# A change to a kernel

A Trainium2 kernel in raw Bass. Each change is traced through the code before it is run; then its result is given, and at the end why.

## The inputs

From the reference program:

~~~python
D_MODEL = 1024
BATCH = 1
SEQ = 256
DEPTH = 1
CHUNK = 64
Q_BLOCK = 128
RWKV_WIDTH = D_MODEL // 2
RWKV_HEAD = 64
RWKV_HEADS = RWKV_WIDTH // RWKV_HEAD
DECAY_LORA = 64
AAA_LORA = 64
GATE_LORA = 128
DIFF_WIDTH = D_MODEL - RWKV_WIDTH
DIFF_HEAD = 64
DIFF_HEADS = DIFF_WIDTH // (2 * DIFF_HEAD)
MEM_LEN = 256
XATTN_HEADS = 4
XATTN_HEAD = D_MODEL // XATTN_HEADS
N_EXPERTS = 32
TOP_K = 4
D_FF = D_MODEL
SWIGLU_LIMIT = 7.0
SWIGLU_ALPHA = 1.702
MOE_BLOCK = 256
NORM_EPS = 1e-5
GN_EPS = 64e-5
RWKV_COL_SIZES = (RWKV_WIDTH, RWKV_WIDTH, RWKV_WIDTH, DECAY_LORA, AAA_LORA, GATE_LORA)
SHIFT_COLS = sum(RWKV_COL_SIZES)
IN_COLS = SHIFT_COLS + 3 * DIFF_WIDTH
kernel_name = "hybrid_rwkv7_diffattn_moe_block"
_drawn_inputs = setup_inputs
def setup_inputs(seed: int = 0) -> dict:
    key = jax.random.key(seed)
    ks = iter(jax.random.split(key, 40))
    L, D, E, F = DEPTH, D_MODEL, N_EXPERTS, D_FF
    nrm = lambda shape, s: jax.random.normal(next(ks), shape, jnp.float32) * s
    ratio = jnp.linspace(0.0, 1.0, RWKV_WIDTH, dtype=jnp.float32)
    return {
        "x": nrm((BATCH, SEQ, D), 1.0),
        "mem": nrm((BATCH, MEM_LEN, D), 1.0),
        "norm1_g": 1.0 + nrm((L, D), 0.02),
        "w_in": nrm((L, D, IN_COLS), D ** -0.5),
        "mu_shift": jax.random.uniform(next(ks), (L, SHIFT_COLS), jnp.float32),
        "w0": (-6.5 + 5.0 * ratio ** 0.9)[None, :] + nrm((L, RWKV_WIDTH), 0.1),
        "w2": nrm((L, DECAY_LORA, RWKV_WIDTH), 0.1 * DECAY_LORA ** -0.5),
        "a0": nrm((L, RWKV_WIDTH), 0.1),
        "a2": nrm((L, AAA_LORA, RWKV_WIDTH), AAA_LORA ** -0.5),
        "g2": nrm((L, GATE_LORA, RWKV_WIDTH), GATE_LORA ** -0.5),
        "k_k": 0.85 + nrm((L, RWKV_WIDTH), 0.02),
        "k_a": 1.0 + nrm((L, RWKV_WIDTH), 0.02),
        "r_k": nrm((L, RWKV_HEADS, RWKV_HEAD), 0.1),
        "lnx_g": 1.0 + nrm((L, RWKV_WIDTH), 0.02),
        "lnx_b": nrm((L, RWKV_WIDTH), 0.02),
        "lam_q1": nrm((L, DIFF_HEAD), 0.1),
        "lam_k1": nrm((L, DIFF_HEAD), 0.1),
        "lam_q2": nrm((L, DIFF_HEAD), 0.1),
        "lam_k2": nrm((L, DIFF_HEAD), 0.1),
        "subln_g": 1.0 + nrm((L, 2 * DIFF_HEAD), 0.02),
        "w_out": nrm((L, D, D), D ** -0.5),
        "norm2_g": 1.0 + nrm((L, D), 0.02),
        "mem_norm_g": 1.0 + nrm((L, D), 0.02),
        "wq_x": nrm((L, D, D), D ** -0.5),
        "wkv_x": nrm((L, D, 2 * D), D ** -0.5),
        "wo_x": nrm((L, D, D), D ** -0.5),
        "norm3_g": 1.0 + nrm((L, D), 0.02),
        "router_w": nrm((L, D, E), D ** -0.5),
        "router_b": nrm((L, E), 0.01),
        "moe_w1": nrm((L, E, D, 2 * F), D ** -0.5),
        "moe_b1": nrm((L, E, 2 * F), 0.01),
        "moe_w2": nrm((L, E, F, D), F ** -0.5),
        "moe_b2": nrm((L, E, D), 0.01),
        "final_g": 1.0 + nrm((D,), 0.02),
    }
def setup_inputs(seed=0):
    import zlib
    import numpy as np
    out = dict(_drawn_inputs(seed))
    spreads = {}
    factors = {'w2': 4.234,
     'k_k': 4.781,
     'k_a': 2.906,
     'lnx_g': 2.67,
     'norm2_g': 5.141,
     'mem_norm_g': 4.244,
     'moe_b1': 38.543,
     'moe_b2': 44.625,
     'final_g': 8.089,
     'norm3_g': 3.971,
     'router_b': 8.0}
    for name, (base, spread) in spreads.items():
        noise = np.random.default_rng([zlib.crc32(name.encode()), seed]).standard_normal(out[name].shape)
        drawn = base * np.exp(spread * noise) if base else spread * noise
        out[name] = __import__('jax').numpy.asarray(drawn.astype(out[name].dtype))
    for name, factor in factors.items():
        out[name] = (out[name] * factor).astype(out[name].dtype)
    return out
~~~

## The kernel

This version passes the check below. Parts that the changes do not touch are left out, as marked.

~~~python
import itertools
from contextlib import ExitStack
# ... lines 3 to 8 stand in the diff
ACT = mybir.ActivationFunctionType
AX = mybir.AxisListType
P = 128
T = 256
NT = T // P
D = 1024
KC = D // P
# ... lines 16 to 18 left out
HD = 64
# ... lines 20 to 22 left out
E = 32
# ... lines 24 to 28 left out
EPS = 1e-5
GN_EPS = 64e-5
LAMBDA_INIT = 0.8 - 0.6
XSCALE = (D // XH) ** -0.5
# ... lines 33 to 38 left out
SLOTS = 5
PER = 3
UNITS_ALL = PER * E
TURN = 5
SPLIT = (5, 7)
WCOL = 256
BLK = 64
# ... lines 46 to 60 left out
def program(nc, a, out):
    with ExitStack() as ctx:
        def sb(name, shape, dt=F32):
            return ctx.enter_context(nc.sbuf_tensor(name, shape, dt))
        sems = {}
        def sem(name):
            if name not in sems:
                sems[name] = ctx.enter_context(nc.semaphore(name))
            return sems[name]
# ... lines 70 to 72 left out
        ps = ctx.enter_context(nc.psum_tensor("ps", [P, 8, 512], F32))
        def cut(at, *shape):
            n = 1
            for s in shape:
                n *= s
            assert at + n <= NF
            v = arena[:, at:at + n]
            if len(shape) == 2:
                v = v.rearrange("p (a b) -> p a b", a=shape[0])
            if len(shape) == 3:
                v = v.rearrange("p (a b c) -> p a b c", a=shape[0], b=shape[1])
            if len(shape) == 4:
                v = v.rearrange("p (a b c d) -> p a b c d", a=shape[0], b=shape[1], c=shape[2])
            return v
# ... lines 87 to 99 left out
        H0, XT0, E0, P0, AR0, BT0, KT0, BK0, GT0, QD0 = 0, 2048, 4096, 11264, 14848, 16896, 17920, 18944, 20992, 22016
# ... lines 101 to 158 left out
        xe, xeT, gg, sg, ll, yy = (cut(M0 + 512 * n, 512) for n in range(6))
        ac, acT = sg, gg
        sel = cut(M0 + 3072, NT, BLK)
        selg = cut(M0 + 3200, NT, P)
        GT = cut(M0 + 3456, T)
# ... lines 164 to 167 left out
        fing = cut(M0 + 4480, D)
        flat = lambda v: v.rearrange("p a b -> p (a b)")
        units = [flat(ring[:, 4 * u:4 * u + 4, :]) for u in range(3)] + [cut(XT0, UNIT), cut(BT0, UNIT)]
        ident = sb("ident", [P, P])
        masks = sb("masks", [P, 4, P])
# ... lines 173 to 188 left out
        st = sb("st", [P, 64])
# ... lines 190 to 203 left out
        def chunk(label, bank=None):
# ... lines 205 to 247 left out
        for nm in ("z2", "z3"):
# ... lines 249 to 306 left out
        def begin(pe, name):
# ... lines 308 to 310 left out
            return ps[:, b, :]
        def done(ins, name):
            ins.then_inc(filled[where[name][0]], 1)
        def product(eng, name):
            b, k = where[name]
            eng.wait_ge(filled[b], k)
            return ps[:, b, :]
        def drain(ins, name):
            ins.then_inc(drained[where[name][0]], 1)
        def taken(eng, name):
            b, k = where[name]
            eng.wait_ge(drained[b], k)
        landed = [sem(f"slot{s}_landed") for s in range(PRE)]
        unit_landed = [sem(f"unit{u}_landed") for u in range(SLOTS)]
        uses = [len(range(u, UNITS_ALL, SLOTS)) for u in range(SLOTS)]
        eused = sem("expert_units_used")
# ... lines 327 to 330 left out
        def rows_dma(eng, rows):
            for name, n in rows:
# ... lines 333 to 337 left out
        def _(sp):
            for i in range(NT):
                sp.dma_start(h[:, i, :], a["x"][0, i * P:(i + 1) * P, :]).then_inc(sem(f"x{i}_in"), 16)
            rows_dma(sp, ROWS[7:])
            w1v, w2v = a["moe_w1"], a["moe_w2"]
            H = UNIT // 2
            def unit(n, half=None):
                e, t = n // PER, n % PER
                src, dst = (w1v[e, t] if t < 2 else w2v[e]), units[n % SLOTS]
                return (dst, src) if half is None else (dst[:, half * H:(half + 1) * H], src[:, half * H:(half + 1) * H])
            def load(n, half=None):
                sp.dma_start(*unit(n, half)).then_inc(unit_landed[n % SLOTS], 16)
            def released(n, half=1):
                e, t = n // PER, n % PER
                if t == 0:
                    sp.wait_ge(eused, 3 * e + half + 1)
                elif half == 0:
                    sp.wait_ge(eused, 3 * e + t + 1)
                else:
                    sp.wait_ge(sem("hid_filled" if t == 1 else "yy_filled"), e + 1)
            early = [1, 4]
            for n, (w, c0) in enumerate(PRE_CHUNKS.values()):
                if n >= PRE:
                    product(sp, ORDER[n - PRE])
                sp.dma_start(ring[:, n % PRE, :].rearrange("p (k n) -> p k n", k=KC),
                             mats[w][:, c0:c0 + WCOL].rearrange("(k p) n -> p k n", p=P)).then_inc(landed[n % PRE], 16)
                if n == 1:
                    sp.dma_start(memN[:, :, :], a["mem"][0].rearrange("(i p) d -> p i d", p=P)).then_inc(sem("mem_in"), 16)
                if n == 2:
                    sp.dma_start(lora[0:64, :], a["w2"][0]).then_inc(sem("lora_in"), 16)
                    sp.dma_start(lora[64:128, :], a["a2"][0]).then_inc(sem("lora_in"), 16)
                    sp.dma_start(g2s[:, :], a["g2"][0]).then_inc(sem("lora_in"), 16)
                    sp.dma_start(rws[:, :, :], a["router_w"][0].rearrange("(k p) e -> p k e", p=P)).then_inc(sem("router_in"), 16)
                    sp.dma_start(rbs[:, :], a["router_b"].to_broadcast([P, E])).then_inc(sem("router_in"), 16)
                    for m, name in enumerate(("lam_q1", "lam_k1", "lam_q2", "lam_k2")):
                        sp.dma_start(lamv[:, m, :], a[name].to_broadcast([P, HD])).then_inc(sem("lam_in"), 16)
                if n >= ORDER.index("out0") + PRE and early:
                    if n == ORDER.index("out0") + PRE:
                        sp.wait_ge(sem("mixers_through"), 1)
                        sp.wait_ge(sem("yT_ready"), NT)
                    load(early.pop(0))
            assert not early
            sp.wait_ge(sem("yy_ready"), 1)
            for c in range(2):
                sp.dma_start(yy[c * BLK:c * BLK + E, :], a["moe_b2"][0][:, c * 512:(c + 1) * 512]).then_inc(sem("b2_in"), 16)
            sp.wait_ge(sem("cross_through"), 1)
            load(2)
            product(sp, "kv7")
            product(sp, "wo2")
            product(sp, "wo3")
            load(0)
            for g in range(4):
                sp.dma_start(b1a[g * E:(g + 1) * E, :], a["moe_b1"][0][:, g * 512:(g + 1) * 512]).then_inc(sem("b1_in"), 16)
# ... lines 391 to 397 stand in the diff
                    released(n - SLOTS, 1)
                    sp.dma_start(*unit(n, 1)).then_inc(sem(f"unit{n}_rest_landed"), 16)
# ... lines 400 to 427 stand in the diff
        @block.gpsimd
        def _(pool):
            g = nc.gpsimd
            n = [0]
            def link(ins):
                n[0] += 1
                ins.then_inc(sem("pool_step"), 1)
                pool.wait_ge(sem("pool_step"), n[0])
            link(g.memset(ident[:, :], 0.0))
            link(g.affine_select(out=ident[:, :], in_=ident[:, :], compare_op=ALU.not_equal, fill=1.0, base=0,
# ... lines 438 to 447 left out
            link(g.memset(masks[:, :, :], 1.0))
            for m in range(4):
                v = masks[:, m, :].rearrange("p (c t) -> p c t", t=CH)
# ... lines 451 to 454 left out
                if m:
                    w = masks[:, m, :]
# ... lines 457 to 472 left out
            hv = hselT[:, :, :].rearrange("p j (q c) -> p j q c", q=2)
            link(g.affine_select(out=hv, in_=hv, compare_op=ALU.not_equal, fill=1.0, base=0,
# ... lines 475 to 488 left out
        def _(act):
            s = nc.scalar
            n = [0]
            def link(ins):
                n[0] += 1
                ins.then_inc(sem("act_step"), 1)
                act.wait_ge(sem("act_step"), n[0])
            rows_dma(act, ROWS[0:7])
            def sumsq(src, col):
                for i in range(NT):
                    link(s.activation(squares[:, :], src[:, i, :], ACT.Square, accum_out=st[:, col + i:col + i + 1]))
                act.sem_inc(sem("stat_ready"), 1)
            act.wait_ge(sem("ones_ready"), 1)
            link(s.activation(st[:, 63:64], ones[:, 0:1], ACT.Square))
            for i in range(NT):
                act.wait_ge(sem(f"x{i}_in"), 16)
                link(s.activation(squares[:, :], h[:, i, :], ACT.Square, accum_out=st[:, 2 + i:3 + i]))
# ... lines 506 to 508 left out
            def copy(dst, name, view=None):
                src = product(act, name)
                drain(s.activation(dst, view(src) if view else src, ACT.Copy), name)
            two = lambda v: v.rearrange("p (a b) -> p a b", a=2)
            def unshifted(m):
                src = two(product(act, f"in{m}"))
                for q in range(2):
                    j = 2 * m + q
                    s.activation(pT[:, j, :], src[:, q, :], ACT.Identity, scale=mu1[:, j:j + 1]).then_inc(sem("unshifted_ready"), 1)
# ... lines 518 to 522 left out
            s.activation(pT[:, 13, :], pT[:, 13, :], ACT.Tanh, scale=0.5).then_inc(sem("gd_tanh_ready"), 1)
# ... lines 524 to 544 left out
            s.activation(t1[:, :, :], cs[:, :, :], ACT.Exp, scale=-1.0).then_inc(sem("exp_ready"), 1)
# ... lines 546 to 580 left out
            def exps(u):
# ... lines 582 to 586 left out
                for c in range(2):
                    src = ps[:, where[f"sc{u}{c}"][0], :]
                    for m, hh in enumerate(heads):
                        col = 8 * u + 4 * c + m
                        ins = s.activation(soft[u][:, c, m * w:(m + 1) * w], src[:, m * w:(m + 1) * w], ACT.Exp, scale=DSCALE,
                                           bias=dst_[:, col:col + 1], accum_out=dst_[:, 32 + col:33 + col])
# ... lines 593 to 595 left out
                    taken(act, f"sc{u}{c}")
                act.sem_inc(sem("dexp_ready"), 1)
            def head_outputs(u):
# ... lines 599 to 601 left out
                taken(act, f"od{u}")
                for hh in heads:
                    link(s.activation(osq[:, :], odn[:, i, hh * P:(hh + 1) * P], ACT.Square,
                                      accum_out=st[:, 8 + 4 * i + hh:9 + 4 * i + hh]))
# ... lines 606 to 612 left out
            taken(act, "bo1")
# ... lines 614 to 627 left out
            for i in range(NT):
                for hh in range(DH):
                    link(s.activation(odn[:, i, hh * P:(hh + 1) * P], odn[:, i, hh * P:(hh + 1) * P], ACT.Copy,
                                      scale=st[:, 8 + 4 * i + hh:9 + 4 * i + hh]))
# ... lines 632 to 635 left out
            for i in range(NT):
                o = product(act, f"odT{i}")
                drain(s.activation(xT[:, NP:KC, i * P:(i + 1) * P], four(o), ACT.Copy, scale=lam[:, 5:6]), f"odT{i}")
            act.wait_ge(sem("centred_ready"), 1)
            for hh in range(NH):
                link(s.activation(osq[:, 0:HD], Yn[:, 0, hh * HD:(hh + 1) * HD], ACT.Square, accum_out=st[:, 16 + hh:17 + hh]))
# ... lines 642 to 646 left out
            for j in range(NP):
                r = ROW["lnx_g"] + j
                ins = s.activation(xT[:, j, P:T], o[:, j, :], ACT.Identity, scale=prm[:, r:r + 1], bias=prm[:, r + 4:r + 5])
# ... lines 650 to 652 left out
            act.wait_ge(sem("h_ready"), 1)
# ... lines 654 to 657 left out
            for m in range(XH // 2):
                for i in range(NT):
                    act.wait_ge(sem("xmax_ready"), 2 * m + i + 1)
                    src = two(ps[:, where[f"xs{m}{i}"][0], :])
                    for q in range(2):
                        col = 4 * m + 2 * i + q
                        ins = s.activation(px[m][:, i, q, :], src[:, q, :], ACT.Exp, scale=st[:, 36 + i:37 + i], bias=xst[:, col:col + 1],
                                           accum_out=xst[:, 8 + col:9 + col])
                        if q == 0:
                            link(ins)
                    drain(ins, f"xs{m}{i}")
            copy(vm[:, :, 3 * WCOL:4 * WCOL], "kv7", two)
            for m in range(XH // 2):
                for q in range(2):
# ... lines 672 to 705 stand in the diff
            def weights(label):
                n = ORDER.index(label)
                pe.wait_ge(landed[n % PRE], 16 * (n // PRE + 1))
                return ring[:, n % PRE, :].rearrange("p (k n) -> p k n", k=KC)
            def turned_parts(label, src):
                w = weights(label)
                o = begin(pe, label)
                for q in range(2):
                    for k in range(KC):
                        ins = t.matmul(o[:, q * T:(q + 1) * T], w[:, k, q * P:(q + 1) * P], src[:, k, :],
                                       start=(k == 0), stop=(k == KC - 1))
                        if k == KC // 2 - 1:
                            yield
                    if q == 0:
                        yield
                done(ins, label)
                yield
            def turned(label, src):
                for _ in turned_parts(label, src):
# ... lines 725 to 734 left out
            def turn4(name, srcs):
                o = begin(pe, name)
                for q, v in enumerate(srcs):
                    ins = t.transpose(o[:, q * P:(q + 1) * P], v, ident[:, :])
# ... lines 739 to 751 left out
            done(t.transpose(o[:, 0:NROWS], prow[:, :], ident[0:NROWS, 0:NROWS]), "prm")
            for q in range(4):
                taken(pe, f"xT{q}")
# ... lines 755 to 769 left out
            for m in range(2):
                for nm, lo, hi, lw_, rhs in (("lw", 0, 64, lora, 12), ("la", 64, 128, lora, 12), ("lg", 0, 128, g2s, 13)):
                    o = begin(pe, f"{nm}{m}")
# ... lines 773 to 775 left out
                    done(ins, f"{nm}{m}")
# ... lines 777 to 786 left out
            for i in range(NT):
                tok = slice(i * P, (i + 1) * P)
                oL = [begin(pe, f"L{i}{q}") for q in range(2)]
                for hh in range(NH):
                    j, q = hh // 2, hh % 2
                    rows = slice(q * HD, (q + 1) * HD)
# ... lines 793 to 804 left out
            def chunk_products(i):
                tok = slice(i * P, (i + 1) * P)
                for hh in range(NH):
                    j, q = hh // 2, hh % 2
                    rows = slice(q * HD, (q + 1) * HD)
# ... lines 810 to 823 left out
            def scores(u):
# ... lines 825 to 827 left out
                for m, hh in enumerate(heads):
                    for c in range(2):
                        rows = slice(c * HD, (c + 1) * HD)
# ... lines 831 to 913 left out
            for i in range(NT):
                oy = [begin(pe, f"Y{i}{q}") for q in range(2)]
                for c in range(4 * i, 4 * i + 4):
# ... lines 917 to 920 left out
                    if 0 < c < NCH - 1:
                        taken(pe, f"PP{c}")
                        o = [begin(pe, f"S{c}{q}") for q in range(2)]
                        for j in range(NP):
                            for q in range(2):
                                rows = slice(q * HD, (q + 1) * HD)
# ... lines 927 to 932 left out
                    for j in range(NP):
                        for q in range(2):
                            rows = slice(q * HD, (q + 1) * HD)
                            ins = t.matmul(oy[q][r, j * HD:(j + 1) * HD], RhT[rows, j, c * CH:(c + 1) * CH], St[rows, c, j, :],
# ... lines 937 to 939 left out
            for _ in filler:
# ... lines 941 to 951 left out
            for i in range(NT):
                taken(pe, f"odT{i}")
# ... lines 954 to 961 left out
            for q in range(4):
                taken(pe, f"h1T{q}")
            for m in range(4):
                turned(f"wq{m}", x2T)
            for m in range(4):
                taken(pe, f"wq{m}")
                taken(pe, f"kv{m}")
# ... lines 969 to 977 left out
            for m in range(4, 8):
                taken(pe, f"kv{m}")
# ... lines 980 to 983 left out
            for m in range(XH // 2):
                for i in range(NT):
                    taken(pe, f"xp{m}{i}")
# ... lines 987 to 993 left out
            for m in range(XH // 2):
                for q in range(2):
                    taken(pe, f"xo{m}{q}")
# ... lines 997 to 1004 left out
            def router(q):
                for i in range(NT):
                    taken(pe, f"h2T{2 * i + q}")
                for i in range(NT):
                    for k in range(4 * q, 4 * q + 4):
                        ins = t.matmul(logits[i][:, 0:E], x3T[:, k, i * P:(i + 1) * P], rws[:, k, :], start=(k == 0),
                                       stop=(k == KC - 1))
                    if q:
                        done(ins, f"logit{i}")
            router(0)
# ... lines 1015 to 1020 stand in the diff
            t.matmul(o[:, E:2 * E], tri[:, :], mask[:, 1, :], start=True, stop=False)
            t.matmul(o[:, E:2 * E], ones[:, :], mask[:, 0, :], start=False, stop=True)
            t.matmul(o[0:1, 2 * E:3 * E], ones[:, 0:1], mask[:, 0, :], start=True, stop=False)
            done(t.matmul(o[0:1, 2 * E:3 * E], ones[:, 0:1], mask[:, 1, :], start=False, stop=True), "pos")
            def gather():
                for i in range(NT):
                    for c in range(2):
                        ins = t.matmul(ps[c * BLK:(c + 1) * BLK, 6, :], sel[:, i, :], h[:, i, c * 512:(c + 1) * 512],
                                       start=(i == 0), stop=(i == NT - 1), skip_group_check=True)
                ins.then_inc(sem("xe_filled"), 1)
            def gather_turn():
                for m in range(4):
                    ins = t.transpose(ps[:, 6, m * P:(m + 1) * P], xe[:, m * P:(m + 1) * P], ident[:, :])
                ins.then_inc(sem("xeT_filled"), 1)
            def gate_turn():
                for i in range(NT):
                    ins = t.transpose(ps[:, 7, i * P:(i + 1) * P], selg[:, i, :], ident[:, :])
                ins.then_inc(sem("GT_filled"), 1)
            def scatter():
                for i in range(NT):
                    for c in range(2):
                        rows = slice(c * BLK, (c + 1) * BLK)
                        ins = t.matmul(ps[:, 2 * i + c, :], GT[rows, i * P:(i + 1) * P], yy[rows, :], start=False, stop=False,
                                       skip_group_check=True)
                ins.then_inc(sem("scattered"), 1)
            for nm in ("xp10", "xp11", "logit0", "pos"):
                taken(pe, nm)
            pe.wait_ge(sem("sel_ready"), 2)
            gather()
            pe.wait_ge(sem("gates_ready"), 1)
            o = begin(pe, "gateT")
            for i in range(NT):
                ins = t.transpose(o[:, i * P:(i + 1) * P], selg[:, i, :], ident[:, :])
            done(ins, "gateT")
            pe.wait_ge(sem("xe_ready"), 1)
            gather_turn()
            pe.wait_ge(sem("npass_ready"), 1)
            np_ = pe.value_load(npass[0:1, 0:1], min_val=1, max_val=PASSES)
# ... lines 1059 to 1065 stand in the diff
                    n = PER * j + t
                    pe.wait_ge(unit_landed[n % SLOTS], landings[n % SLOTS] * 16 + (n // SLOTS * 16 + 16))
# ... lines 1068 to 1073 stand in the diff
                    for c in range(2):
                        g = slice((2 * b + c) * E, (2 * b + c + 1) * E)
                        t.matmul(ps[c * BLK:(c + 1) * BLK, 4 + b, :], onehot[g, :], b1a[g, :], start=True, stop=False,
                                 tile_position=((2 * b + c) * E, c * BLK), skip_group_check=True)
                pe.wait_ge(sem("xeT_ready"), it + 1)
                for u in range(2):
                    w = arrived(u)
                    for k in range(4 * u, 4 * u + 4):
                        for b in range(2):
                            for c in range(2):
                                f0 = (k % 4) * SLOT + b * F + c * 512
                                col = (k % 4) * P + (k // 4) * BLK
                                ins = t.matmul(ps[c * BLK:(c + 1) * BLK, 4 + b, :], xeT[:, col:col + BLK], w[:, f0:f0 + 512],
# ... lines 1087 to 1107 stand in the diff
                    col = (k % 4) * P + (k // 4) * BLK
                    for c in range(2):
                        f0 = k * D + c * 512
                        ins = t.matmul(ps[c * BLK:(c + 1) * BLK, 7, :], acT[:, col:col + BLK], w[:, f0:f0 + 512],
# ... lines 1112 to 1119 stand in the diff
                return [a] + [b] * (SLOTS - 1)
            with pe.Fori(0, np_) as q_:
                with pe.Fori(0, E // TURN) as r:
                    landings = landings_before(q_, r * PER)
                    first = pe.snap(q_ * E + r * TURN)
                    for j in range(TURN):
                        expert(pe.snap(first + j) if j else first, j, landings, q_)
                landings = landings_before(q_, E // TURN * PER)
                for j in range(E % TURN):
                    expert(pe.snap(q_ * E + (E // TURN * TURN + j)), j, landings, q_, j == E % TURN - 1)
            n_it = pe.snap(np_ * E)
            pe.wait_ge(sem("GT_ready"), n_it + 1)
            pe.wait_ge(sem("yy_ready"), n_it + 1)
# ... lines 1133 to 1141 stand in the diff
            n = [0]
            def link(ins):
                n[0] += 1
                ins.then_inc(sem("dve_step"), 1)
                dve.wait_ge(sem("dve_step"), n[0])
            def dlink(ins, name):
                drain(ins, name)
                taken(dve, name)
            four = lambda x: x.rearrange("p (h k) -> p h k", h=4)
            two = lambda x: x.rearrange("p (a b) -> p a b", a=2)
            def rsqrt(y, x, s1, s2):
                link(v.tensor_scalar(s1, x, -0.5, None, ALU.mult))
                link(v.tensor_scalar(y.bitcast(I32), x.bitcast(I32), -0.5, 1597463007.0, ALU.mult, ALU.add))
                for _ in range(3):
                    link(v.tensor_tensor(s2, y, y, ALU.mult))
                    link(v.tensor_tensor(s2, s2, s1, ALU.mult))
                    link(v.scalar_tensor_tensor(out=y, in0=s2, scalar=1.5, in1=y, op0=ALU.add, op1=ALU.mult))
            def rstd(c0, c1, width, eps):
                x = st[:, c0:c1]
                link(v.tensor_scalar(x, x, 1.0 / width, eps, ALU.mult, ALU.add))
                rsqrt(x, x, wk[:, 0:c1 - c0], wk[:, 32:32 + c1 - c0])
            def take_rows(s, dst, g):
                for i in range(NT):
                    for q in range(2):
                        nm = f"{s}T{2 * i + q}"
                        o = four(product(dve, nm))
                        drain(v.tensor_tensor(dst[:, 4 * q:4 * q + 4, i * P:(i + 1) * P], o, gbc(g, 4 * q, 4), ALU.mult), nm)
            for i in range(NT):
                dve.wait_ge(sem("x_stat_ready"), i + 1)
                rstd(2 + i, 3 + i, D, EPS)
                v.tensor_scalar(xs[:, i, :], h[:, i, :], st[:, 2 + i:3 + i], None, ALU.mult).then_inc(sem("x_scaled"), 1)
# ... lines 1173 to 1177 left out
            link(v.tensor_scalar(mu1[:, :], prm[:, ROW["mu_shift"]:ROW["mu_shift"] + 14], -1.0, 1.0, ALU.mult, ALU.add))
# ... lines 1179 to 1181 left out
            rstd(0, 2, D, EPS)
            for i in range(NT):
                v.tensor_scalar(memN[:, i, :], memN[:, i, :], st[:, i:i + 1], None, ALU.mult).then_inc(sem("mem_scaled"), 1)
            dve.wait_ge(sem("const_ready"), 1)
            shifts = [0]
            def shift(m):
# ... lines 1188 to 1190 left out
                for q in range(2):
                    j = 2 * m + q
                    mu = prm[:, ROW["mu_shift"] + j:ROW["mu_shift"] + j + 1]
                    ins = v.scalar_tensor_tensor(out=pT[:, j, 1:T], in0=src[:, q, 0:T - 1], scalar=mu, in1=pT[:, j, 1:T],
                                                 op0=ALU.mult, op1=ALU.add)
# ... lines 1196 to 1199 left out
            pr = lambda nm, j: prm[:, ROW[nm] + j:ROW[nm] + j + 1]
# ... lines 1201 to 1210 left out
            link(v.tensor_scalar(pT[:, 13, :], pT[:, 13, :], 0.5, 0.5, ALU.mult, ALU.add))
# ... lines 1212 to 1276 left out
            def masked(i):
                for hh in range(NH):
                    o = product(dve, f"LGMH{i}{hh}")
                    drain(v.tensor_tensor(LGMH[:, i, hh, :], o, masks[:, :, :].rearrange("p a b -> p (a b)"), ALU.mult), f"LGMH{i}{hh}")
# ... lines 1281 to 1327 left out
            for q in range(4):
                i, h0 = q // 2, 4 * (q % 2)
                o = four(product(dve, f"z3{q}"))
                drain(v.tensor_tensor(Zf[:, i, h0:h0 + 4, :], o, Z1[:, i, h0:h0 + 4, :], ALU.add), f"z3{q}")
            for i in range(NT):
                o = four(product(dve, f"Rh{i}"))
                drain(v.tensor_tensor(RhT[:, :, i * P:(i + 1) * P], o, AR[:, :, i, 1, :], ALU.add), f"Rh{i}")
# ... lines 1335 to 1359 left out
            for c in range(1, NCH - 1):
# ... lines 1361 to 1363 left out
                for q in range(2):
                    rows = slice(q * HD, (q + 1) * HD)
# ... lines 1366 to 1398 left out
            def take_half(s, q, dst, g):
                for i in range(NT):
                    nm = f"{s}T{2 * i + q}"
                    o = four(product(dve, nm))
                    drain(v.tensor_tensor(dst[:, 4 * q:4 * q + 4, i * P:(i + 1) * P], o, gbc(g, 4 * q, 4), ALU.mult), nm)
            def residual(w, s, dst, g):
                for m in range(4):
                    o = two(product(dve, f"{w}{m}"))
                    hv = h[:, :, m * WCOL:(m + 1) * WCOL]
# ... lines 1408 to 1411 left out
                dve.sem_inc(sem("h_ready"), 1)
                take_half(s, 1, dst, g)
            v.memset(yy[:, :], 0.0).then_inc(sem("yy_ready"), 1)
# ... lines 1415 to 1434 left out
            for m in range(XH // 2):
                for i in range(NT):
                    nm = f"xp{m}{i}"
# ... lines 1438 to 1449 left out
            for i in range(NT):
                drain(v.scalar_tensor_tensor(out=lg[:, i, :], in0=product(dve, f"logit{i}")[:, 0:E], scalar=st[:, 6 + i:7 + i],
                                             in1=rbs[:, :], op0=ALU.mult, op1=ALU.add), f"logit{i}")
            for i in range(NT):
                taken(dve, f"logit{i}")
# ... lines 1455 to 1481 left out
            link(v.scalar_tensor_tensor(out=queue[:, :, :], in0=o[:, 0:NT * E].rearrange("p (i e) -> p i e", i=NT), scalar=1.0,
                                        in1=mask[:, :, :], op0=ALU.add, op1=ALU.mult))
            link(v.tensor_scalar(post[:, :, 0, :], queue[:, :, :], -1.0, None, ALU.add))
            postv = [post[:, i, :, :].rearrange("p k e -> p (k e)") for i in range(NT)]
            for i in range(NT):
                v.tensor_scalar(sel[:, i, :], iota[:, 0:BLK], postv[i][:, 0:1], st[:, 6 + i:7 + i], ALU.is_equal, ALU.mult).then_inc(sem("sel_ready"), 1)
            link(v.reduce_max(rt[0:1, 48:49], o[0:1, 2 * E:3 * E], AX.X))
            link(v.tensor_scalar(rt[0:1, 49:50], rt[0:1, 48:49], float(BLK), 1.0, ALU.is_gt, ALU.add))
            for k in range(2, PASSES):
                link(v.tensor_scalar(rt[0:1, 50:51], rt[0:1, 48:49], float(k * BLK), None, ALU.is_gt))
                link(v.tensor_tensor(rt[0:1, 49:50], rt[0:1, 49:50], rt[0:1, 50:51], ALU.add))
            dlink(v.tensor_copy(npass[0:1, 0:1], rt[0:1, 49:50]), "pos")
            dve.sem_inc(sem("npass_ready"), 1)
            for k in range(1, PASSES + 1):
                ins = v.tensor_scalar(post[:, :, k, :], queue[:, :, :], -1.0 - BLK * k, None, ALU.add)
# ... lines 1497 to 1499 left out
            def take_block():
                v.tensor_tensor(xeT[:, :].rearrange("p (m c t) -> p m c t", m=4, c=2),
                                ps[:, 6, :].rearrange("p (m c t) -> p m c t", m=4, c=2), gains, ALU.mult).then_inc(sem("xeT_ready"), 1)
# ... lines 1503 to 1505 left out
            with dve.Fori(0, np_) as q_:
                with dve.Fori(0, E) as e:
                    it = dve.snap(q_ * E + e)
                    dve.wait_ge(sem("GT_ready"), it + 1)
                    for i in range(NT):
                        v.tensor_scalar(selg[:, i, :], iota[:, :], postv[i][:, bass.ds(it, 1)], gate[:, i, bass.ds(e, 1)],
                                        ALU.is_equal, ALU.mult).then_inc(sem("selg_ready"), 1)
                    dve.wait_ge(sem("xe_filled"), it + 1)
                    for i in range(NT):
                        v.tensor_scalar(sel[:, i, :], iota[:, 0:BLK], postv[i][:, bass.ds(it + 1, 1)], st[:, 6 + i:7 + i], ALU.is_equal, ALU.mult)\
                            .then_inc(sem("sel_ready"), 1)
                    dve.wait_ge(sem("hid_filled"), it + 1)
                    v.tensor_scalar(gg[:, :], ps[:, 4, :], 7.0, None, ALU.min).then_inc(sem("gate_ready"), 1)
                    v.tensor_scalar(ll[:, :], ps[:, 5, :], 7.0, -7.0, ALU.min, ALU.max).then_inc(sem("lin_read"), 1)
                    v.tensor_copy(onehot[:, :], identE[:, bass.ds(e + 1, 1)].to_broadcast([P, BLK])).then_inc(sem("onehot_ready"), 1)
                    dve.wait_ge(sem("lin_read"), it + 2)
                    dve.wait_ge(sem("gate_ready"), it + 1)
                    v.scalar_tensor_tensor(out=ll[:, :], in0=ll[:, :], scalar=1.0, in1=gg[:, :], op0=ALU.add, op1=ALU.mult)\
                        .then_inc(sem("swi_step"), 1)
                    dve.wait_ge(sem("swi_step"), it + 1)
                    dve.wait_ge(sem("sig_ready"), it + 1)
                    v.tensor_tensor(ac[:, :], ll[:, :], sg[:, :], ALU.mult).then_inc(sem("ac_ready"), 1)
                    dve.wait_ge(sem("xeT_filled"), it + 2)
# ... lines 1529 to 1548 stand in the diff
def kernel(**inputs):
    import numpy as _np
    import concourse.bacc as _bacc
    from concourse import mybir as _mybir
    from concourse.bass_utils import run_bass_kernel_spmd as _run
    nc = _bacc.Bacc("TRN2", target_bir_lowering=False, num_devices=1)
    arrays, aps = {}, {}
    packed = {
        "moe_w1": lambda v: v[0].reshape(E, 2, 4, P, 2 * F).transpose(0, 1, 3, 2, 4).reshape(E, 2, P, UNIT),
        "moe_w2": lambda v: v[0].reshape(E, KC, P, D).transpose(0, 2, 1, 3).reshape(E, P, UNIT),
# ... lines 1559 to 1564 left out
    out = nc.dram_tensor("out_0", (1, T, D), F32, kind="ExternalOutput").ap()
# ... lines 1566 to 1568 left out
~~~

## The check

Each version is built for the chip and then run in the instruction-level simulator with its race detector on. The run must end, and the outputs must be finite and agree with the reference within bounds. A version can fail by a data race, a semaphore race, a deadlock, NaN or inf, wrong values, a read of memory that it has not written, or a refusal by the build. The simulator fills memory that was never written with NaN and refuses most reads of bytes that still belong to an earlier tile.

## Change 1, to the kernel above

~~~diff
--- before.py
+++ after.py
@@ -3,6 +3,7 @@
 import concourse.bass as bass
 from concourse import mybir
 F32 = mybir.dt.float32
+BF16 = mybir.dt.bfloat16
 I32 = mybir.dt.int32
 U32 = mybir.dt.uint32
 ALU = mybir.AluOpType
@@ -391,7 +392,12 @@
             sp.dma_start(fing[:, :], a["final_g"].unsqueeze(0).to_broadcast([P, D])).then_inc(sem("fing_in"), 16)
             product(sp, "logit1")
             load(3)
-            for n in range(SLOTS, UNITS_ALL - 1):
+            def load_last():
+                for n in range(UNITS_ALL - PER, UNITS_ALL):
+                    yield n
+                    load(n, 0)
+                    sp.dma_start(*unit(n, 1)).then_inc(sem(f"last{n % PER}_rest_landed"), 16)
+            for n in range(SLOTS, UNITS_ALL - PER):
                 if n in SPLIT:
                     released(n - SLOTS, 0)
                     load(n, 0)
@@ -400,28 +406,28 @@
                 else:
                     released(n - SLOTS)
                     load(n)
-            released(UNITS_ALL - 1 - SLOTS)
-            load(UNITS_ALL - 1, 0)
-            sp.dma_start(*unit(UNITS_ALL - 1, 1)).then_inc(sem("last_rest_landed"), 16)
+            for n in load_last():
+                released(n - SLOTS)
             sp.wait_ge(sem("npass_ready"), 1)
             np_ = sp.value_load(npass[0:1, 0:1], min_val=1, max_val=PASSES)
             with sp.If(np_ > 1):
                 with sp.Fori(1, np_) as q:
                     sp.wait_ge(sem("yy_filled"), q * E)
-                    for n in range(UNITS_ALL):
+                    def released_again(n):
+                        e, t = n // PER, n % PER
+                        if t == 0:
+                            sp.wait_ge(eused, q * (3 * E) + (3 * e + 2))
+                        else:
+                            sp.wait_ge(sem("hid_filled" if t == 1 else "yy_filled"), q * E + (e + 1))
+                    for n in range(UNITS_ALL - PER):
                         if n >= SLOTS:
-                            e, t = (n - SLOTS) // PER, (n - SLOTS) % PER
-                            if t == 0:
-                                sp.wait_ge(eused, q * (3 * E) + (3 * e + 2))
-                            else:
-                                sp.wait_ge(sem("hid_filled" if t == 1 else "yy_filled"), q * E + (e + 1))
-                        if n < UNITS_ALL - 1:
-                            load(n)
-                    load(UNITS_ALL - 1, 0)
-                    sp.dma_start(*unit(UNITS_ALL - 1, 1)).then_inc(sem("last_rest_landed"), 16)
+                            released_again(n - SLOTS)
+                        load(n)
+                    for n in load_last():
+                        released_again(n - SLOTS)
             for i in range(NT):
                 for c in range(2):
-                    sp.wait_ge(sem("y_ready"), 2 * i + c + 1)
+                    sp.wait_ge(sem(f"y{i}_ready"), c + 1)
                     sp.dma_start(out[0, i * P:(i + 1) * P, c * 512:(c + 1) * 512], h[:, i, c * 512:(c + 1) * 512])\
                       .then_inc(sem("out_written"), 16)
             sp.wait_ge(sem("out_written"), 64)
@@ -672,34 +678,50 @@
                     copy(oT[:, 4 * m + 2 * q:4 * m + 2 * q + 2, :], f"xo{m}{q}", two)
             act.wait_ge(sem("h_ready"), 2)
             sumsq(h, 6)
-            for nm in ("wo2", "wo3", "h2T0", "h2T1"):
-                taken(act, nm)
-            for b in range(4):
-                s.activation(ps[:, b, :], masks[:, :, :].rearrange("p a b -> p (a b)"), ACT.Copy, scale=0.0).then_inc(sem("sums_zeroed"), 1)
             act.wait_ge(sem("top_ready"), 1)
             for i in range(NT):
                 s.activation(rt[:, 24 + 4 * i:28 + 4 * i], rt[:, 8 * i:8 * i + 4], ACT.Exp, bias=rt[:, 16 + i:17 + i],
                              accum_out=rt[:, 18 + i:19 + i]).then_inc(sem("gexp_ready"), 1)
+            act.wait_ge(sem("sums_opened"), 4)
+            for b in range(4):
+                s.activation(ps[:, b, :], h[:, b // 2, b % 2 * 512:(b % 2 + 1) * 512], ACT.Copy).then_inc(sem("sums_begun"), 1)
             product(act, "gateT")
             s.activation(GT[:, :], ps[:, where["gateT"][0], 0:T], ACT.Copy).then_inc(sem("GT_ready"), 1)
             act.wait_ge(sem("xe_filled"), 1)
             s.activation(xe[:, :], ps[:, 6, :], ACT.Copy).then_inc(sem("xe_ready"), 1)
             act.wait_ge(sem("npass_ready"), 1)
             np_ = act.value_load(npass[0:1, 0:1], min_val=1, max_val=PASSES)
+            def sigmoid(it):
+                act.wait_ge(sem("gate_ready"), it + 1)
+                s.activation(sg[:, :], gg[:, :], ACT.Sigmoid, scale=1.702).then_inc(sem("sig_ready"), 1)
+            def take_gathered(it):
+                act.wait_ge(sem("GT_filled"), it + 1)
+                s.activation(GT[:, :], ps[:, 7, 0:T], ACT.Copy).then_inc(sem("GT_ready"), 1)
+                act.wait_ge(sem("xe_filled"), it + 2)
+                s.activation(xe[:, :], ps[:, 6, :], ACT.Copy).then_inc(sem("xe_ready"), 1)
+            def take_turned(it):
+                act.wait_ge(sem("acT_filled"), it + 1)
+                s.activation(acT[:, :], ps[:, 7, :], ACT.Copy).then_inc(sem("acT_ready"), 1)
             with act.Fori(0, np_) as q:
-                with act.Fori(0, E) as e:
+                with act.Fori(0, E - 1) as e:
                     it = act.snap(q * E + e)
-                    act.wait_ge(sem("gate_ready"), it + 1)
-                    s.activation(sg[:, :], gg[:, :], ACT.Sigmoid, scale=1.702).then_inc(sem("sig_ready"), 1)
-                    act.wait_ge(sem("GT_filled"), it + 1)
-                    s.activation(GT[:, :], ps[:, 7, 0:T], ACT.Copy).then_inc(sem("GT_ready"), 1)
-                    act.wait_ge(sem("xe_filled"), it + 2)
-                    s.activation(xe[:, :], ps[:, 6, :], ACT.Copy).then_inc(sem("xe_ready"), 1)
-                    act.wait_ge(sem("acT_filled"), it + 1)
-                    s.activation(acT[:, :], ps[:, 7, :], ACT.Copy).then_inc(sem("acT_ready"), 1)
-            for i in range(NT):
-                act.wait_ge(sem("h_ready"), 3 + i)
-                s.activation(cut(P0 + i * D, D), h[:, i, :], ACT.Square, accum_out=st[:, 32 + i:33 + i]).then_inc(sem("out_stat_ready"), 1)
+                    sigmoid(it)
+                    take_gathered(it)
+                    take_turned(it)
+                it = act.snap(q * E + (E - 1))
+                take_gathered(it)
+                sigmoid(it)
+                take_turned(it)
+            for i in range(NT):
+                act.wait_ge(sem("sum_ready"), 2 * i + 2)
+                if i == 1:
+                    act.wait_ge(sem("scaled_by_gain"), 2)
+                s.activation(cut(P0 + i * D, D), ps[:, 2 * i:2 * i + 2, :].rearrange("p a b -> p (a b)"), ACT.Square,
+                             accum_out=st[:, 32 + i:33 + i]).then_inc(sem("out_stat_ready"), 1)
+            act.wait_ge(sem("out_rstd_ready"), 2)
+            for c in range(2):
+                hv = h[:, 1, c * 512:(c + 1) * 512]
+                s.activation(hv, hv, ACT.Copy, scale=st[:, 37:38]).then_inc(sem("y1_ready"), 1)
         @block.tensor
         def _(pe):
             t = nc.tensor
@@ -1015,6 +1037,11 @@
             pe.wait_ge(sem("h_cols_ready"), 8)
             turn_half("h2", 1, h)
             router(1)
+            for nm in ("wo2", "wo3", "h2T0", "h2T1"):
+                taken(pe, nm)
+            for b in range(4):
+                t.matmul(ps[:, b, :], ident[:, :].bitcast(BF16)[:, 0:P], masks[:, :, :].rearrange("p a b -> p (a b)").bitcast(BF16)[:, 0:512],
+                         start=True, stop=True).then_inc(sem("sums_opened"), 1)
             pe.wait_ge(sem("mask_ready"), 1)
             o = begin(pe, "pos")
             t.matmul(o[:, 0:E], tri[:, :], mask[:, 0, :], start=True, stop=True)
@@ -1059,7 +1086,7 @@
             taken(pe, "h2T2")
             pe.wait_ge(sem("GT_ready"), 1)
             pe.wait_ge(sem("b2_in"), 32)
-            pe.wait_ge(sem("sums_zeroed"), 4)
+            pe.wait_ge(sem("sums_begun"), 4)
             pe.wait_ge(sem("b1_in"), 64)
             def expert(it, j, landings, q_, last=False):
                 def arrived(t):
@@ -1068,6 +1095,20 @@
                     if n in SPLIT:
                         pe.wait_ge(sem(f"unit{n}_rest_landed"), 16)
                     return units[n % SLOTS]
+                def rest_arrived(t):
+                    if last:
+                        pe.wait_ge(sem(f"last{t}_rest_landed"), q_ * 16 + 16)
+                def move():
+                    pe.wait_ge(sem("GT_ready"), it + 1)
+                    pe.wait_ge(sem("yy_ready"), it + 1)
+                    scatter()
+                    pe.wait_ge(sem("selg_ready"), it * 2 + 2)
+                    gate_turn()
+                    pe.wait_ge(sem("sel_ready"), it * 2 + 4)
+                    gather()
+                def turn_gathered():
+                    pe.wait_ge(sem("xe_ready"), it + 2)
+                    gather_turn()
                 pe.wait_ge(sem("onehot_ready"), it + 1)
                 pe.wait_ge(sem("lin_read"), it + 1)
                 for b in range(2):
@@ -1087,21 +1128,22 @@
                                                start=False, stop=(k == KC - 1), skip_group_check=True)
                         if k in (1, 3):
                             ins.then_inc(eused, 1)
+                        if k in (1, 5):
+                            rest_arrived(u)
+                    if last and u == 0:
+                        move()
                 ins.then_inc(sem("hid_filled"), 1)
-                pe.wait_ge(sem("GT_ready"), it + 1)
-                pe.wait_ge(sem("yy_ready"), it + 1)
-                scatter()
-                pe.wait_ge(sem("selg_ready"), it * 2 + 2)
-                gate_turn()
-                pe.wait_ge(sem("sel_ready"), it * 2 + 4)
-                gather()
+                if last:
+                    turn_gathered()
+                else:
+                    move()
                 pe.wait_ge(sem("GT_ready"), it + 2)
                 pe.wait_ge(sem("ac_ready"), it + 1)
                 for m in range(4):
                     ins = t.transpose(ps[:, 7, m * P:(m + 1) * P], ac[:, m * P:(m + 1) * P], ident[:, :])
                 ins.then_inc(sem("acT_filled"), 1)
-                pe.wait_ge(sem("xe_ready"), it + 2)
-                gather_turn()
+                if not last:
+                    turn_gathered()
                 pe.wait_ge(sem("acT_ready"), it + 1)
                 w = arrived(2)
                 for k in range(KC):
@@ -1112,8 +1154,7 @@
                                        start=(k == 0), stop=(k == KC - 1), skip_group_check=True)
                     if k == 3:
                         ins.then_inc(eused, 1)
-                        if last:
-                            pe.wait_ge(sem("last_rest_landed"), q_ * 16 + 16)
+                        rest_arrived(2)
                 ins.then_inc(sem("yy_filled"), 1)
             def landings_before(q_, turns):
                 a, b = (pe.snap(q_ * uses[s] + turns) for s in (0, 1))
@@ -1133,9 +1174,8 @@
             for i in range(NT):
                 for c in range(2):
                     rows = slice(c * BLK, (c + 1) * BLK)
-                    ins = t.matmul(ps[:, 2 * i + c, :], GT[rows, i * P:(i + 1) * P], yy[rows, :], start=False, stop=True,
-                                   skip_group_check=True)
-                ins.then_inc(sem("sum_ready"), 1)
+                    t.matmul(ps[:, 2 * i + c, :], GT[rows, i * P:(i + 1) * P], yy[rows, :], start=False, stop=True,
+                             skip_group_check=True).then_inc(sem("sum_ready"), 1)
         @block.vector
         def _(dve):
             v = nc.vector
@@ -1529,20 +1569,27 @@
                     take_block()
                     dve.wait_ge(sem("yy_filled"), it + 1)
                     v.tensor_copy(yy[:, :], ps[:, 7, :]).then_inc(sem("yy_ready"), 1)
-            for i in range(NT):
-                dve.wait_ge(sem("sum_ready"), i + 1)
-                for c in range(2):
-                    hv = h[:, i, c * 512:(c + 1) * 512]
-                    link(v.tensor_tensor(hv, ps[:, 2 * i + c, :], hv, ALU.add))
-                dve.sem_inc(sem("h_ready"), 1)
-            dve.wait_ge(sem("out_stat_ready"), NT)
-            rstd(32, 34, D, EPS)
             dve.wait_ge(sem("fing_in"), 16)
-            for i in range(NT):
-                for c in range(2):
-                    cols = slice(c * 512, (c + 1) * 512)
-                    v.scalar_tensor_tensor(out=h[:, i, cols], in0=h[:, i, cols], scalar=st[:, 32 + i:33 + i], in1=fing[:, cols],
-                                           op0=ALU.mult, op1=ALU.mult).then_inc(sem("y_ready"), 1)
+            for c in range(2):
+                cols = slice(c * 512, (c + 1) * 512)
+                dve.wait_ge(sem("sum_ready"), 3 + c)
+                v.tensor_tensor(h[:, 1, cols], ps[:, 2 + c, :], fing[:, cols], ALU.mult).then_inc(sem("scaled_by_gain"), 1)
+            def out_rstd(i):
+                dve.wait_ge(sem("out_stat_ready"), i + 1)
+                x, y, s2 = st[:, 34 + i:35 + i], st[:, 36 + i:37 + i], st[:, 38 + i:39 + i]
+                link(v.tensor_scalar(x, st[:, 32 + i:33 + i], -0.5 / D, -0.5 * EPS, ALU.mult, ALU.add))
+                link(v.tensor_scalar(y.bitcast(I32), x.bitcast(I32), -0.5, 519526879.0, ALU.mult, ALU.add))
+                for _ in range(3):
+                    link(v.scalar_tensor_tensor(out=s2, in0=y, scalar=y, in1=x, op0=ALU.mult, op1=ALU.mult))
+                    link(v.scalar_tensor_tensor(out=y, in0=s2, scalar=1.5, in1=y, op0=ALU.add, op1=ALU.mult))
+                dve.sem_inc(sem("out_rstd_ready"), 1)
+                return y
+            y = out_rstd(0)
+            out_rstd(1)
+            for c in range(2):
+                cols = slice(c * 512, (c + 1) * 512)
+                v.scalar_tensor_tensor(out=h[:, 0, cols], in0=ps[:, c, :], scalar=y, in1=fing[:, cols], op0=ALU.mult,
+                                       op1=ALU.mult).then_inc(sem("y0_ready"), 1)
 _INS = ["x", "mem", "norm1_g", "w_in", "mu_shift", "w0", "w2", "a0", "a2", "g2", "k_k", "k_a", "r_k", "lnx_g", "lnx_b",
         "lam_q1", "lam_k1", "lam_q2", "lam_k2", "subln_g", "w_out", "norm2_g", "mem_norm_g", "wq_x", "wkv_x", "wo_x",
         "norm3_g", "router_w", "router_b", "moe_w1", "moe_b1", "moe_w2", "moe_b2", "final_g"]
~~~

### Trace

1. The hunks, in the diff's order.
   - `BF16` is added.
   - SP: `load_last` splits units 93, 94 and 95, with semaphores `last0/1/2_rest_landed`. `released_again` serves the repeated passes. Output waits become `y0_ready` and `y1_ready`.
   - ACT: the zeroing of banks 0-3 becomes a copy of `h` after `sums_opened`. The last expert is peeled and reordered. The final squares read PSUM, and row block 1 of `h` is scaled on ACT.
   - PE: four bf16 matmuls open banks 0-3. The last expert moves `move()` and `turn_gathered()`. `sum_ready` counts 4.
   - DVE: a new tail with `scaled_by_gain`, `out_rstd` on `st` columns 32 to 39, and `y0_ready`.

2. SP generator. `for n in load_last(): released(n - SLOTS)` runs the body at `yield n`, before `load(n, 0)` resumes. For n=93, unit 88 is e=29, t=1, so the wait is `hid_filled` >= 30. For 94, unit 89 gives `yy_filled` >= 30. For 95, unit 90 gives `eused` >= 92. Expert 30 posts 91 at k=1, 92 at k=3 and 93 in w2, so 92 means unit 90 is fully read. All 96 units remain covered, and after the third yield the load still runs.

3. Does the split break landing counts? Each of 93-95 still gives its slot semaphore one +16, through the first half. Locally j=1 gives n=3,4,5, slots 3,4,0, and globally 93%5=3, 94%5=4, 95%5=0. The halves are 4096 columns each: first-layer k%4 in 0,1 and w2 k in 0..3. `rest_arrived(u)` stands after k=1 and k=5, and `rest_arrived(2)` after k=3, each before the first read of the second half.

4. Repeated passes. At q=1, n=93 waits `hid_filled` >= 32+30, matching the old formula. The wait on a rest semaphore is `q_*16+16`. The next pass begins after `yy_filled` >= q*E, which follows every earlier wait on it, so increments of two passes cannot mix.

5. Opening the sums. `ident` as bf16 is [128,256], cut to 128. The masks are 512 fp32, so 1024 bf16, cut to 512. Both operands are bf16 in SBUF and the output is [128,512] fp32, exactly one bank. Mask and identity words hold 1.0 or 0.0, whose halves are finite. The contents do not matter because ACT overwrites them after `sums_opened` = 4. What matters is that `start=True, stop=True` sets the bits of all 512 columns in all quadrants.

6. Does a later scatter add to the ACT data? The Trainium skill's PSUM page says ScalarE writes leave `has_written` alone and a matmul without `first_mm` accumulates where the bit is set. Banks 0-3 get only `start=False` matmuls afterwards. Could `pos` or `gateT` start a group there? Their bank assignment is among left-out lines, but the old version zeroed banks 0-3 on ACT unordered against both, and scattered without reset, so neither could use those banks. The seed therefore survives.

7. Order around the seed. PE takes `wo2`, `wo3`, `h2T0`, `h2T1` before opening. ACT waited `h_ready` 2 before copying `h`, and PE waits `sums_begun` 4 before its first scatter. A cycle? ACT waits `top_ready`, a DVE step after the logits, then `sums_opened`, which PE issues before `mask_ready`. PE waits nothing from ACT's seeding before it opens the banks. No cycle.

8. Peeled expert, it=31. PE: bias, k=0..3, then scatter after `GT_ready` 32 and `yy_ready` 32. Gate turn into bank 7 follows `yy_ready` 32, so the old bank 7 data is copied. Gather into bank 6 follows `xeT_ready` 32. DVE writes `selg` after `GT_ready` 32 and `sel` after `xe_filled` 32, both before its `hid_filled` wait. So move can finish before the hidden sum does.

9. ACT at 31: `take_gathered` waits `GT_filled` 32 and `xe_filled` 33, then sigmoid waits `gate_ready` 32. PE's `turn_gathered` waits `xe_ready` 33, given without needing sigmoid. PE next needs `GT_ready` 33 and `ac_ready` 32; DVE needs `sig_ready` 32, reached after the ACT copies. The chain advances.

10. Could the early turn damage xeT? It writes bank 6 after ACT has read it. DVE overwrites xeT only after `xeT_filled` 33, and that transpose follows k=7 on PE, whose matmuls complete in program order. `ac` shares `sg` and `acT` shares `gg`: ACT writes acT after `acT_filled`, which follows `ac_ready` and hence both reads of gg. The next pass starts with the same counts as before.

11. `hid_filled` attaches to the outer `ins`. The functions that `move()` calls have their own local `ins`, and u=1 reassigns `ins` anyway. The increment marks the k=7 matmul.

12. Final banks. `sum_ready` rises 1,2,3,4 for banks 0,1,2,3. DVE reads bank 2 at 3 and bank 3 at 4. ACT reads banks 0,1 at 2, and banks 2,3 only at 4 with `scaled_by_gain` 2. DVE returns to banks 0,1 after `out_stat_ready` 1 and 2. No two engines share a bank unordered.

13. The reciprocal root. x is -0.5(ms+eps), negative. Its signed bits are -2^31 + b - 2^23. Times -0.5 this gives 1073741824 - b/2 + 4194304, and adding 519526879 gives 1597463007 - b/2, the old seed. Then s2=y*y*x and y=(s2+1.5)*y is the Newton step. Each step is linked. Columns 32-39 separate i=0 (32,34,36,38) from i=1 (33,35,37,39). Column 37 is what ACT uses.

14. Writers of h. DVE writes row block 1 after `sum_ready` 3, past every gather and ACT's seed read. ACT rescales it after `scaled_by_gain` 2 and `out_rstd_ready` 2. DVE writes block 0 with one PSUM input, SBUF `fing` and scalar column 36. SP waits c+1 on a semaphore with one producer each. The residual is not added twice: the tail takes the sums from PSUM only.

15. The ACT square scratch at P0 has the old address and size; its i=0 write still follows the block 0 scatters. A two-bank read of 1024 elements is below ScalarE's 4K limit.

16. The riskiest new access is the scatter onto the ACT-written `h`. It is closed by the `start=True` matmuls plus `pe.wait_ge(sem("sums_begun"), 4)`. No printed line leads to a fault, so the forecast is a pass, with some residue in left-out bank tables and the bitcast views.

Verdict before the run: it passes the check (chance of passing: 85 in 100).

### Result

The version passed the check. It also gave the right result on a Trainium2 chip.

## Why change 1 passed

A near version failed with a data race:

~~~text
PsumBankConflict: PSUM bank conflict (core 0): Activation READ(ps) and the earlier DVE READ(ps) both use PSUM bank 0, partitions 0-31, and nothing orders them: the earlier instruction is DVE instruction #757 and engine Activation is only synchronized with DVE instructions through #756.
Prior Instruction I-4590 : DVE TensorTensor wait:S[sum_ready]>=1 out=[dt.float32@arena_set:[[25088, 128], [1, 512]]] in=[dt.float32@ps_set:[[4096, 128], [1, 512]], dt.float32@arena_set+15744:[[25088, 128], [1, 512]]] op=AluOpType.mult  update:S[scaled_by_gain]++1
[cut]
~~~

From that version to this one (the hunks that bear on the fault; 4 others are left out):

~~~diff
--- before.py
+++ after.py
@@ -715,11 +715,12 @@
             for i in range(NT):
                 act.wait_ge(sem("sum_ready"), 2 * i + 2)
+                if i == 1:
+                    act.wait_ge(sem("scaled_by_gain"), 2)
                 s.activation(cut(P0 + i * D, D), ps[:, 2 * i:2 * i + 2, :].rearrange("p a b -> p (a b)"), ACT.Square,
                              accum_out=st[:, 32 + i:33 + i]).then_inc(sem("out_stat_ready"), 1)
-            act.wait_ge(sem("scaled_by_gain"), 2)
-            act.wait_ge(sem("out_rstd_ready"), 1)
+            act.wait_ge(sem("out_rstd_ready"), 2)
             for c in range(2):
-                hv = h[:, 0, c * 512:(c + 1) * 512]
-                s.activation(hv, hv, ACT.Copy, scale=st[:, 36:37]).then_inc(sem("y_ready"), 1)
+                hv = h[:, 1, c * 512:(c + 1) * 512]
+                s.activation(hv, hv, ACT.Copy, scale=st[:, 37:38]).then_inc(sem("y1_ready"), 1)
         @block.tensor
         def _(pe):
@@ -1567,6 +1573,6 @@
             for c in range(2):
                 cols = slice(c * 512, (c + 1) * 512)
-                dve.wait_ge(sem("sum_ready"), c + 1)
-                v.tensor_tensor(h[:, 0, cols], ps[:, c, :], fing[:, cols], ALU.mult).then_inc(sem("scaled_by_gain"), 1)
+                dve.wait_ge(sem("sum_ready"), 3 + c)
+                v.tensor_tensor(h[:, 1, cols], ps[:, 2 + c, :], fing[:, cols], ALU.mult).then_inc(sem("scaled_by_gain"), 1)
             def out_rstd(i):
                 dve.wait_ge(sem("out_stat_ready"), i + 1)
@@ -1579,11 +1585,10 @@
                 dve.sem_inc(sem("out_rstd_ready"), 1)
                 return y
-            out_rstd(0)
-            y = out_rstd(1)
+            y = out_rstd(0)
+            out_rstd(1)
             for c in range(2):
                 cols = slice(c * 512, (c + 1) * 512)
-                dve.wait_ge(sem("sum_ready"), 3 + c)
-                v.scalar_tensor_tensor(out=h[:, 1, cols], in0=ps[:, 2 + c, :], scalar=y, in1=fing[:, cols], op0=ALU.mult,
-                                       op1=ALU.mult).then_inc(sem("y1_ready"), 1)
+                v.scalar_tensor_tensor(out=h[:, 0, cols], in0=ps[:, c, :], scalar=y, in1=fing[:, cols], op0=ALU.mult,
+                                       op1=ALU.mult).then_inc(sem("y0_ready"), 1)
 _INS = ["x", "mem", "norm1_g", "w_in", "mu_shift", "w0", "w2", "a0", "a2", "g2", "k_k", "k_a", "r_k", "lnx_g", "lnx_b",
         "lam_q1", "lam_k1", "lam_q2", "lam_k2", "subln_g", "w_out", "norm2_g", "mem_norm_g", "wq_x", "wkv_x", "wo_x",
~~~

The tail could most easily have broken where ACT and DVE both read the sum banks. PE raises `sum_ready` once per bank: 1, 2, 3, 4 for banks 0, 1, 2, 3.

In the near version DVE read bank 0 at `sum_ready` >= 1, while ACT's two-bank square read banks 0 and 1 at `sum_ready` >= 2. Both waits are on PE, and neither orders ACT after DVE. The wait `act.wait_ge(sem("scaled_by_gain"), 2)` stood only after both squares. The message names this pair: DVE TensorTensor #757, waiting `S[sum_ready]>=1`, and an Activation read of bank 0 synchronized only through #756.

Here DVE first reads `ps[:, 2 + c, :]` at `sum_ready` 3 and 4, while ACT's first square reads banks 0 and 1. Before squaring banks 2 and 3, ACT passes `if i == 1:` with `act.wait_ge(sem("scaled_by_gain"), 2)`. DVE's later reads of banks 0 and 1 follow `out_rstd(0)`, which waits `out_stat_ready` 1.

The deciding rule comes from the message and the Trainium skill's PSUM page: two engines on one bank and quadrant must be ordered, even when both only read. The page measured ScalarE-read with VectorE-read colliding on trn2.

The seed of `h` holds because the `sums_opened` matmuls set the bits first, and `sums_begun` 4 precedes every scatter.

The trace in hindsight. Step 12 decided it: it lists which bank each engine reads at which `sum_ready` count and finds `scaled_by_gain` 2 ahead of ACT's read of banks 2 and 3. Steps 6 and 7 close the seed. One premise of step 6 does not hold as written: the old ACT code zeroed banks 0-3 before the `gexp_ready` exponentials, and the gates that `gateT` transposes are built from those, so the zeroing was not unordered against `gateT`. Its conclusion stands, because a `gateT` in banks 0-3 would have left its data under scatters that never reset them. The sums recount: `eused` 92 for unit 90, and 1073741824 + 4194304 + 519526879 = 1597463007.

Step 6 rested on left-out bank assignments for `pos` and `gateT`, inferred from the old kernel. Step 5 rested partly on left-out lines for the contents of `masks`. The pass settles both doubts for this build, together with the bitcast operands and the reordered last expert in the passes that ran; whether a second pass ran is not shown. Step 16 ranked the seed above the bank sharing that failed in the near version.

To carry over. When a tail is changed so that ACT and DVE both read PSUM directly, list each read by bank and check that every shared bank has a wait between those two engines; a common wait on PE's semaphore does not order them, even for two reads.
